# A change to a kernel

A Trainium2 kernel in Tile for eight cores. Each change is traced through the code before it is run; then its result is given, and at the end why.

## The inputs

From the reference program:

~~~python
D_MODEL = 1024
BATCH = 1
SEQ = 512
DEPTH = 1
CHUNK = 64
MIX_WIDTH = D_MODEL
A_HEADS = 8
A_KV_HEADS = 2
A_HEAD_DIM = 64
A_WIDTH = A_HEADS * A_HEAD_DIM
WINDOW = 128
WINDOW_CHUNKS = max(1, round(WINDOW / CHUNK))
B_HEADS = 4
B_KEY_DIM = 128
B_VAL_DIM = 128
B_WIDTH = B_HEADS * B_VAL_DIM
ROPE_BASE = 10000.0
GN_EPS = 1e-5
REL_BUCKETS = 32
REL_MAX_DIST = 128
N_GROUPS = 4
EXPERTS_PER_GROUP = 4
N_EXPERTS = N_GROUPS * EXPERTS_PER_GROUP
TOP_K_IN_GROUP = 2
D_EXPERT = 512
RMS_EPS = 1e-6
IN_SPLITS = [A_WIDTH, A_KV_HEADS * A_HEAD_DIM, A_KV_HEADS * A_HEAD_DIM,
             B_HEADS * B_KEY_DIM, B_HEADS * B_KEY_DIM, B_WIDTH, B_WIDTH]
IN_COLS = sum(IN_SPLITS)
kernel_name = "hymba_swa_sink_retention_hier_moe"
_drawn_inputs = setup_float32
def setup_float32(seed: int = 0) -> dict:
    key = jax.random.key(0)
    ks = jax.random.split(key, 17)
    f = jnp.float32
    nrm = lambda k, shape, s: jax.random.normal(k, shape, f) * s
    return {
        "x": nrm(ks[0], (BATCH, SEQ, D_MODEL), 1.0),
        "norm1_g": 1.0 + nrm(ks[1], (DEPTH, D_MODEL), 0.01),
        "w_in": nrm(ks[2], (DEPTH, D_MODEL, IN_COLS), D_MODEL ** -0.5),
        "attn_sinks": nrm(ks[3], (DEPTH, A_HEADS), 0.5),
        "rel_bias": nrm(ks[4], (REL_BUCKETS, A_HEADS), 0.5),
        "ret_gn_g": 1.0 + nrm(ks[5], (DEPTH, B_WIDTH), 0.01),
        "w_out": nrm(ks[6], (DEPTH, MIX_WIDTH, D_MODEL), MIX_WIDTH ** -0.5),
        "norm2_g": 1.0 + nrm(ks[7], (DEPTH, D_MODEL), 0.01),
        "router_group_w": nrm(ks[8], (DEPTH, D_MODEL, N_GROUPS), D_MODEL ** -0.5),
        "router_group_b": nrm(ks[9], (DEPTH, N_GROUPS), 0.01),
        "router_expert_w": nrm(ks[10], (DEPTH, D_MODEL, N_EXPERTS), D_MODEL ** -0.5),
        "router_expert_b": nrm(ks[11], (DEPTH, N_EXPERTS), 0.01),
        "w_gate": nrm(ks[12], (DEPTH, N_EXPERTS, D_MODEL, D_EXPERT), D_MODEL ** -0.5),
        "w_up": nrm(ks[13], (DEPTH, N_EXPERTS, D_MODEL, D_EXPERT), D_MODEL ** -0.5),
        "w_down": nrm(ks[14], (DEPTH, N_EXPERTS, D_EXPERT, D_MODEL), D_EXPERT ** -0.5),
        "final_norm_g": 1.0 + nrm(ks[15], (D_MODEL,), 0.01),
    }
def setup_float32(seed=0):
    import zlib
    import numpy as np
    out = dict(_drawn_inputs(seed))
    spreads = {}
    factors = {'norm1_g': 3.044,
     'attn_sinks': 64.0,
     'ret_gn_g': 5.344,
     'norm2_g': 4.455,
     'router_group_b': 36.768,
     'router_expert_b': 16.765,
     'final_norm_g': 32.846}
    for name, (base, spread) in spreads.items():
        noise = np.random.default_rng([zlib.crc32(name.encode()), seed]).standard_normal(out[name].shape)
        drawn = base * np.exp(spread * noise) if base else spread * noise
        out[name] = __import__('jax').numpy.asarray(drawn.astype(out[name].dtype))
    for name, factor in factors.items():
        out[name] = (out[name] * factor).astype(out[name].dtype)
    return out
def setup_inputs():
    return {k: jnp.asarray(v).astype(jnp.bfloat16) for k, v in setup_float32(0).items()}
~~~

## The kernel

This version passes the check below. Parts that the changes do not touch are left out, as marked.

~~~python
import math
import numpy as np
from concourse import mybir
import concourse.bass as bass
F32 = mybir.dt.float32
BF = mybir.dt.bfloat16
I32 = mybir.dt.int32
ALU = mybir.AluOpType
ACT = mybir.ActivationFunctionType
AX = mybir.AxisListType
CORES = ("core_a", "core_b", "hbm")
CAP = 96
ROWS = 16
G8 = [list(range(8))]
def input_shard_spec():
    return {
        "w_gate": (None, CORES, None, None),
        "w_up": (None, CORES, None, None),
        "w_down": (None, CORES, None, None),
    }
def _bucket(rel):
    n = np.abs(rel)
    large = 8 + (
        np.log(np.maximum(n, 1).astype(np.float32) / np.float32(8))
        / np.float32(math.log(16))
        * np.float32(8)
    ).astype(np.int32)
    large = np.minimum(large, 15)
    return np.where(rel > 0, 16, 0) + np.where(n < 8, n, large)
def _tables():
    import ml_dtypes
    bf = ml_dtypes.bfloat16
    t = {}
    inv = (10000.0 ** (-np.arange(64, dtype=np.float32) / np.float32(64))).astype(np.float32)
    ang = (np.arange(512, dtype=np.float32)[:, None] * inv[None]).astype(np.float32)
    cos, sin = np.cos(ang.astype(np.float64)), np.sin(ang.astype(np.float64))
    half_tab = np.concatenate([cos, -sin, sin], axis=1).astype(np.float32)
    m = np.arange(128)[:, None]
    n = np.arange(128)[None, :]
    rot = np.stack([half_tab[256 * (c % 2) : 256 * (c % 2) + 256].reshape(2, 128, 192).transpose(1, 0, 2) for c in range(8)])
    dec = np.zeros((4, 128, 128), np.float32)
    col = np.zeros((8, 128, 7), np.float32)
    for c in range(8):
        h, half = c // 2, c % 2
# ... lines 45 to 48 left out
        col[c, :, 1] = g**-256.0
        col[c, :, 2] = 16 * (np.arange(128) // 16)
        for i in range(2):
            loc = 128 * i + np.arange(128.0)
            col[c, :, 3 + i] = g ** (255.0 - loc)
            col[c, :, 5 + i] = g ** (loc + 1.0) * 128.0**-0.5
    t["rot"] = rot
    t["dec"] = dec
    t["col"] = col
    rel = np.arange(-191, 128)
    t["onehot"] = (np.arange(32)[:, None] == _bucket(rel)[None, :]).astype(bf)
    q = 127 - np.arange(128)[:, None]
    cc = np.arange(192)[None, :]
    jw = cc - 64 * (q // 64)
    amask = np.zeros((2, 128, 2, 192), np.float32)
    amask[:] = np.where((jw >= 0) & (jw < 128), 0.0, -1e30)[None, :, None, :]
    amask[0, :, 0, 0:64] = -1e30
    t["amask"] = amask.astype(bf)
    p = np.arange(128)
    c32 = np.zeros((128, 256), np.float32)
    c32[:, 0:128] = np.eye(128)
    c32[:, 128:192] = p[:, None] % 64 == np.arange(64)[None, :]
    c32[:, 192:256] = 1.0
    t["c32"] = c32
    t["ij"] = np.concatenate([np.eye(128), np.eye(128)[::-1]], axis=1).astype(bf)
    cb = np.zeros((128, 960), np.float32)
    same = p[:, None] // 16 == p[None, :] // 16
    cb[:, 0:128] = same & (p[:, None] < p[None, :])
    cb[:, 768:896] = same
    q64 = np.arange(64)
    cb[0:64, 896:960] = (q64[:, None] // 32 == q64[None, :] // 32) & (q64[:, None] < q64[None, :])
    cb[:, 128:256] = p[:, None] < p[None, :]
    cb[:, 256:384] = 1.0
    cb[:, 384:512] = p[None, :]
    for a in range(4):
        for b in range(16):
            cb[np.arange(8) * 16 + b, 512 + a * 64 + a * 16 + b] = 1.0
    t["cb"] = cb.astype(bf)
    return t
def kernel(tc, ins, outs):
    nc = tc.nc
    pid = nc.partition_id()
    T = {k: nc.inline_tensor(v, name="tab_" + k) for k, v in _tables().items()}
    scr = nc.dram_tensor("bias_scratch", [8 * 319], BF, kind="Internal")
# ... lines 93 to 95 left out
    V, S, P, PE = nc.vector, nc.scalar, nc.gpsimd, nc.tensor
    from contextlib import ExitStack
    with ExitStack() as es:
        cp = es.enter_context(tc.sbuf_pool(name="cp", bufs=1))
        wp = es.enter_context(tc.sbuf_pool(name="wp", bufs=2))
        def T1(shape, dt, name, tag=None):
            return cp.tile(shape, dt, name=name, tag=tag or name)
        def after(inst, other, sync=False):
            kind = mybir.DependencyClass.Sync if sync else mybir.DependencyClass.NoSync
            name = other if isinstance(other, str) else other.ins.name
            tc.add_manual_dep(inst.ins, name, mybir.DependencyInfo(kind, mybir.DependencyReason.DATA), reason="order")
        half = pid % 2
        duo = pid // 2
        def pinned(eng):
            last = [None]
            class Pin:
                def __getattr__(self, op):
                    f = getattr(eng, op)
                    def call(*args, **kw):
                        inst = f(*args, **kw)
                        if last[0] is not None:
                            after(inst, last[0])
                        last[0] = inst
                        return inst
                    return call
            return Pin()
        PE, V, S, P = pinned(nc.tensor), pinned(nc.vector), pinned(nc.scalar), pinned(nc.gpsimd)
        ij = T1([128, 256], BF, "ij")
        xt = T1([128, 3, 1024], BF, "xt", "s0")
        g8 = [T1([8, 128], BF, f"g8{i}") for i in range(2)]
        oh = T1([32, 319], BF, "oh")
        rb = T1([32, 8], BF, "rb")
        nc.sync.dma_start(out=xt[:, 1, :], in_=x[bass.ds(256 * half, 128), :])
        nc.sync.dma_start(out=xt[0:64, 0, :], in_=x[bass.ds(192 * half, 64), :])
        nc.scalar.dma_start(out=ij[:], in_=T["ij"][:, :])
        for i, name in enumerate(("norm1_g", "norm2_g")):
            nc.scalar.dma_start(out=g8[i][:], in_=ins[name][0].rearrange("(k p) -> k p", p=128))
        nc.scalar.dma_start(out=oh[:], in_=T["onehot"][:, :])
        nc.scalar.dma_start(out=rb[:], in_=ins["rel_bias"][:, :])
        nc.sync.dma_start(out=xt[:, 2, :], in_=x[bass.ds(256 * half + 128, 128), :])
        win = T1([128, 8, 768], BF, "win", "s3")
        wv = w_in.rearrange("(k p) c -> p k c", p=128)
        def load_win(src, dst, n):
            return nc.sync.dma_start(out=win[:, :, dst : dst + n], in_=wv[:, :, bass.ds(src, n)])
        rot = T1([128, 2, 192], F32, "rot")
        load_win(1280 + 128 * duo, 0, 128)
        load_win(1792 + 128 * duo, 128, 128)
        nc.sync.dma_start(out=rot[:], in_=T["rot"][bass.ds(pid, 1)].rearrange("o p t c -> (o p) t c"))
        c32 = T1([128, 256], F32, "c32")
        nc.sync.dma_start(out=c32[:], in_=T["c32"][:, :])
        load_win(768 + 128 * duo, 256, 128)
        load_win(2304 + 128 * duo, 640, 128)
        load_win(512 + 64 * (pid // 4), 512, 64)
        load_win(640 + 64 * (pid // 4), 576, 64)
        load_qa = load_win(128 * duo, 384, 128)
        ident = c32[:, 0:128]
        col = T1([128, 7], F32, "col")
        nc.gpsimd.dma_start(out=col[:], in_=T["col"][bass.ds(pid, 1)].rearrange("o p c -> (o p) c"))
        sinkb = T1([128, 2], BF, "sinkb")
        nc.gpsimd.dma_start(out=sinkb[:], in_=ins["attn_sinks"][0:1, bass.ds(2 * duo, 2)].partition_broadcast(128))
        dec = T1([128, 128], F32, "dec")
        nc.gpsimd.dma_start(out=dec[:], in_=T["dec"][bass.ds(duo, 1)].rearrange("o m n -> (o m) n"))
        gnb = T1([128, 128], BF, "gnb")
        nc.gpsimd.dma_start(out=gnb[:], in_=ins["ret_gn_g"][0:1, bass.ds(128 * duo, 128)].partition_broadcast(128))
        amask = T1([128, 2, 192], BF, "amask")
        nc.gpsimd.dma_start(out=amask[:], in_=T["amask"][bass.ds(half, 1)].rearrange("o p t c -> (o p) t c"))
        identb = ij[:, 0:128]
        mhalf = T1([128, 4], F32, "mhalf")
        V.memset(mhalf[:], -0.5)
        def rsqrt(o, i, eps):
            V.tensor_scalar(o, i, eps, None, ALU.add)
            return P.tensor_tensor(o, o, mhalf[0 : o.shape[0], 0 : o.shape[1]], ALU.pow)
        def prsqrt(o, i, eps):
            P.tensor_scalar(o, i, eps, None, ALU.add)
            return P.tensor_tensor(o, o, mhalf[0 : o.shape[0], 0 : o.shape[1]], ALU.pow)
        fp_ctx = tc.psum_pool(name="fp", bufs=4)
        fp = fp_ctx.__enter__()
        pj_ctx = tc.psum_pool(name="pjp", bufs=4)
        pjp = pj_ctx.__enter__()
        def PS(shape, name, dt=F32):
            return fp.tile(shape, dt, name=name, tag="a")
        def PJ(name):
            return pjp.tile([128, 512], F32, name=name, tag="pj")
# ... lines 179 to 184 left out
        def idle(n):
            for _ in range(n):
                PE.matmul(wps[:], lhsT=zt[:, 0:128], rhs=zt[:], start=True, stop=True)
        idle(4)
        g12 = T1([128, 16], F32, "g12")
# ... lines 190 to 196 left out
        fps = PS([2, 319], "fps")
        PE.matmul(fps[:], lhsT=rbd[:], rhs=oh[:], start=True, stop=True)
        fsb = T1([2, 319], BF, "fsb")
        S.activation(fsb[:], fps[:], ACT.Copy, scale=8.0)
        hk = T1([128, 2, 192], BF, "hk")
        for h in range(2):
# ... lines 203 to 207 left out
        junk = wp.tile([128, 1024], BF, name="junk")
        V.scalar_tensor_tensor(junk[:], xt[:, 1, :], 1.0, xt[:, 1, :], ALU.mult, ALU.mult, accum_out=ssq[:, 1:2])
        junk = wp.tile([128, 1024], BF, name="junk")
        V.scalar_tensor_tensor(junk[:], xt[:, 2, :], 1.0, xt[:, 2, :], ALU.mult, ALU.mult, accum_out=ssq[:, 2:3])
        xh = T1([128, 8, 320], BF, "xh", "s1")
        xl = T1([128, 8, 320], BF, "xl", "s2")
        toks = (slice(0, 64), slice(64, 192), slice(192, 320))
        pk = [PJ("pk0"), PJ("pk1")]
        def part(out, t, k, c0, c1):
            for n, src in enumerate((xh, xl)):
                PE.matmul(out, lhsT=src[:, k, toks[t]], rhs=win[:, k, c0:c1], start=k == 0 and n == 0, stop=k == 7 and n == 1)
        def proj(out, t, c0, c1):
            for k in range(8):
                part(out, t, k, c0, c1)
        def turned(k):
            tp = PS([128, 320], "tp")
            ks_ = slice(128 * k, 128 * k + 128)
            PE.matmul(tp[:, 64:192], lhsT=xt[:, 1, ks_], rhs=identb, start=True, stop=True)
            PE.matmul(tp[:, 0:64], lhsT=xt[:, 0, ks_], rhs=identb[:, 0:64], start=True, stop=True)
            PE.matmul(tp[:, 192:320], lhsT=xt[:, 2, ks_], rhs=identb, start=True, stop=True)
            S.activation(xh[:, k, :], tp[:], ACT.Copy, scale=g1[:, k : k + 1])
            V.scalar_tensor_tensor(xl[:, k, :], tp[:], g1[:, k : k + 1], xh[:, k, :], ALU.mult, ALU.subtract)
        for k in range(3):
# ... lines 231 to 241 left out
        junk = wp.tile([128, 1024], BF, name="junk")
        S.activation(junk[0:64], xt[0:64, 0, :], ACT.Square, accum_out=ssq[0:64, 0:1])
        dg = T1([128, 320], F32, "dg")
        for t in range(2):
# ... lines 246 to 256 left out
        def rotate(dst, src, r, tab):
            ta = wp.tile([128, 128], F32, name="ta")
            tb = wp.tile([128, 128], F32, name="tb")
            V.scalar_tensor_tensor(
                ta[:].rearrange("p (u c) -> p u c", u=2), src.rearrange("p (u c) -> p u c", u=2), r,
                tab[:, 0:64].unsqueeze(1).to_broadcast([128, 2, 64]), ALU.mult, ALU.mult,
            )
            V.scalar_tensor_tensor(tb[:, 0:64], src[:, 64:128], r, tab[:, 64:128], ALU.mult, ALU.mult)
            V.scalar_tensor_tensor(tb[:, 64:128], src[:, 0:64], r, tab[:, 128:192], ALU.mult, ALU.mult)
            V.tensor_tensor(dst, ta[:], tb[:], ALU.add)
        for t in range(2):
            r = rs1[:, t + 1 : t + 2]
            rotate(rk[:, t, :], pk[t][:, 0:128], rkq[:, t : t + 1], rot[:, t, :])
            pv = PJ("pv")
            proj(pv[:, 0:128], t + 1, 128, 256)
            S.activation(vt[:, t, :], pv[:, 0:128], ACT.Copy, scale=r)
        prsqrt(rs1[0:64, 0:1], ssq[0:64, 0:1], 1024e-6)
        P.tensor_scalar(dg[0:64, toks[0]], identb[0:64, 0:64], rs1[0:64, 0:1], None, ALU.mult)
# ... lines 275 to 279 left out
        lst0 = PS([128, 128], "lst0")
        PE.matmul(lst0[:], lhsT=rk[:, 0, :], rhs=vt[:, 0, :], start=True, stop=True)
        l0g = T1([128, 128], F32, "l0g")
        S.activation(l0g[:], lst0[:], ACT.Copy, scale=col[:, 1:2])
        rall = T1([128, 8, 128], F32, "rall", "s4")
        ag = tc.collective(replica_groups=G8, shared_outs=[rall[:]], sems=1)
        cc = ag.__enter__()
        inc = cc.remote_dma_broadcast_einops(rall[:], lsum[:], remote_sem=cc.sems[0], repeat="R p f -> S p R f")
        trig_state = cc.last_trigger.ins.name
        cc.wait_inc(cc.sems[0], inc, acquire=[rall[:]])
        ag.__exit__(None, None, None)
        SP = pinned(nc.sync)
        after(load_qa, trig_state, True)
        late = []
        def later(out, in_):
            i = SP.dma_start(out=out, in_=in_)
            after(i, load_qa)
            late.append(i)
# ... lines 298 to 300 left out
        rbb = T1([64, 20], BF, "rbb")
        cb = T1([128, 960], BF, "cb")
        gfb = T1([64, 512], BF, "gfb")
        gfv = ins["final_norm_g"].rearrange("(h d) -> h d", h=2)
# ... lines 305 to 309 left out
        def load_wo(k):
            later(wo[:, k : k + 2], wov[:, k : k + 2])
        load_wo(4)
        load_wo(6)
        for t in range(2):
            for hf in range(2):
                p0 = 32 * t + 16 * hf
                later(xo[p0 : p0 + 16, :], x[bass.ds(256 * hf + 128 * t + 16 * pid, 16), :])
        load_wo(0)
        later(rwb[:, :, 0:4], ins["router_group_w"][0].rearrange("(k p) e -> p k e", p=128))
        later(rwb[:, :, 4:20], ins["router_expert_w"][0].rearrange("(k p) e -> p k e", p=128))
        later(cb[:], T["cb"][:, :])
        load_wo(2)
        later(rbb[:, 0:4], ins["router_group_b"][0:1, :].partition_broadcast(64))
# ... lines 324 to 327 left out
        def load_moe(e, w, src, n):
            v = ins[src][0, e].rearrange("(k p) f -> p k f", p=128)
            for q in range(2):
                later(w[:, e, n * q : n * q + n], v[:, n * q : n * q + n])
# ... lines 332 to 336 left out
        def ret_query(t):
            pq = PJ("pq")
            proj(pq[:, 0:128], t + 1, 256, 384)
            rotate(rq[:, t, :], pq[:, 0:128], rkq[:, 2 + t : 3 + t], rot[:, t, :])
# ... lines 341 to 345 left out
        for t in range(2):
            P.tensor_tensor(hm[:, t], hk[:], amask[:, t, :].unsqueeze(1).to_broadcast([128, 2, 192]), ALU.add)
        nsink = T1([128, 2], F32, "nsink")
        P.tensor_scalar(nsink[:], sinkb[:], -1.0, None, ALU.mult)
        ptl = [T1([128, 2, 256], F32, f"pt{t}") for t in range(2)]
        rr = T1([128, 2, 128], F32, "rr")
        P.tensor_scalar(rr[:, 0, :], rall[:, bass.ds(2 * duo, 1), :].rearrange("p o f -> p (o f)"), col[:, 0:1], None, ALU.mult)
        P.tensor_tensor(rr[:, 1, :], l0g[:], rr[:, 0, :], ALU.add)
        P.memset(ptl[1][:, :, 0:64], 0.0)
        def to_T(dst, src):
            tt = PS([128, 128], "tt")
            PE.transpose(tt[:], src, ident)
            S.copy(dst, tt[:])
        sds, zbs, sms, pts, vgs = [], [], [], [], []
        def att_scores(t):
            c = slice(128 * t, 128 * t + 128)
            sa = [PS([128, 192], f"sa{h}") for h in range(2)]
            for h in range(2):
                PE.matmul(sa[h][:], lhsT=ij[:, 128:256], rhs=hm[:, t, h], start=True, stop=False)
            for h in range(2):
                hp_ = slice(64 * h, 64 * h + 64)
                PE.matmul(sa[h][:], lhsT=aqT[hp_, c], rhs=(ak2 if h else kv)[hp_, 128 * t : 128 * t + 192], start=False, stop=True)
            return sa
        def ret_scores(t):
            sp_ = PJ("sps")[:, 0:128]
            PE.matmul(sp_, lhsT=kT[:, t, :], rhs=qT[:, t, :], start=True, stop=True)
            sd = T1([128, 128], F32, f"sd{t}")
            V.tensor_tensor(sd[:], sp_, dec[:], ALU.mult)
            sds.append(sd)
        def softmax(t, sa):
            sm = T1([128, 16], F32, f"sm{t}")
            for h in range(2):
                V.tensor_reduce(sm[:, h : h + 1], sa[h][:], AX.X, ALU.max)
            V.scalar_tensor_tensor(sm[:, 2:4], sm[:, 0:2], -0.125, nsink[:], ALU.mult, ALU.min)
            for h in range(2):
                S.activation(ptl[t][:, h, 64:256], sa[h][:], ACT.Exp, bias=sm[:, 2 + h : 3 + h], scale=0.125, accum_out=sm[:, 4 + h : 5 + h])
            V.tensor_tensor(sm[:, 6:8], sm[:, 2:4], nsink[:], ALU.subtract)
            S.activation(sm[:, 8:10], sm[:, 6:8], ACT.Exp)
            sms.append(sm)
        def prob_turn(t):
            k0 = 64 if t == 0 else 0
            pT = [PS([128, 2, 128], f"pT{i}") for i in range(2)]
            for h in range(2):
                PE.transpose(pT[0][0 : 128 - k0, h, :], ptl[t][:, h, k0:128], ident)
            for h in range(2):
                PE.transpose(pT[1][:, h, :], ptl[t][:, h, 128:256], ident)
            return pT
        def prob_copy(t, pT):
            kk = 64 if t == 0 else 128
            sm = sms[t]
            pTs = T1([128, 2, 2, 128], F32, f"pTs{t}")
            S.copy(pTs[0:kk, 0], pT[0][0:kk])
            V.tensor_copy(pTs[:, 1], pT[1][:])
            V.tensor_tensor(sm[:, 10:12], sm[:, 4:6], sm[:, 8:10], ALU.add)
            V.reciprocal(sm[:, 12:14], sm[:, 10:12])
            pts.append(pTs)
        def gate(t):
            vg = PJ("vg")
            proj(vg[:, 0:128], t + 1, 640, 768)
            vgs.append(vg)
        ops = []
        def ret_out_mm(t):
            o_ps = PJ("ops")[:, 0:128]
            PE.matmul(o_ps, lhsT=sds[t][:], rhs=vt[:, t, :], start=True, stop=False)
            PE.matmul(o_ps, lhsT=qT[:, t, :], rhs=rr[:, t, :], start=False, stop=True)
            ops.append(o_ps)
# ... lines 412 to 414 left out
        def ret_stat():
            for t in range(2):
                V.bn_stats(st[:, t], ops[t])
                V.bn_aggr(mv[:, t], st[:, t])
            prsqrt(rv[:], mv[:, :, 1], 1e-5)
        def ret_gate(t):
            th = T1([128, 128], F32, f"th{t}")
            S.activation(th[:], vgs[t][:, 0:128], ACT.Tanh, scale=rh[:, t : t + 1])
            gt = T1([128, 128], F32, f"gt{t}")
            V.scalar_tensor_tensor(gt[:], vgs[t][:, 0:128], rs1[:, t + 1 : t + 2], gn[:], ALU.mult, ALU.mult)
            V.scalar_tensor_tensor(th[:], th[:], 1.0, gt[:], ALU.add, ALU.mult)
            return th, gt
        def ret_mul(t, th, gt):
            V.scalar_tensor_tensor(gt[:], ops[t], mv[:, t, 0:1], th[:], ALU.subtract, ALU.mult)
        def ret_snd(t, gt):
            S.activation(snd[:, 1, t, :], gt[:], ACT.Copy, scale=rv[:, t : t + 1])
        def att_out(t):
            ya = PS([128, 2, 64], "ya")
            kk = 128 if t else 64
            for h in range(2):
                PE.matmul(ya[:, h, :], lhsT=pts[t][0:kk, 0, h, :], rhs=va[0:kk, t, :], start=True, stop=False)
                PE.matmul(ya[:, h, :], lhsT=pts[t][:, 1, h, :], rhs=va[:, t + 1, :], start=False, stop=True)
            for h in range(2):
                S.activation(snd[:, 0, t, 64 * h : 64 * h + 64], ya[:, h, :], ACT.Copy, scale=sms[t][:, 12 + h : 13 + h])
        aqk = [None, None]
        def queries(t):
            aqk[t] = PJ("aqk")
            feature_major(aqk[t][:, 0:128], 384, 64 + 128 * t, 192 + 128 * t)
            V.tensor_tensor(aqT[:, 128 * t : 128 * t + 128], aqk[t][:, 0:128], rbc[:, 64 + 128 * t : 192 + 128 * t], ALU.mult)
        def feature_major(out, w0, c0, c1):
            for k in range(8):
                for n, src in enumerate((xh, xl)):
                    PE.matmul(out, lhsT=win[:, k, w0 : w0 + 128], rhs=src[:, k, c0:c1], start=k == 0 and n == 0, stop=k == 7 and n == 1)
        def keys_values(t):
            c0, c1 = (0, 192) if t == 0 else (192, 320)
            p = aqk[t][:, 128 : 128 + c1 - c0]
            feature_major(p, 512, c0, c1)
            V.tensor_tensor(kv[:, c0:c1], p, rbc[:, c0:c1], ALU.mult)
            P.tensor_copy(ak2[64:128, c0:c1], kv[0:64, c0:c1])
        def deliver(sem, b, t):
            inc = cc.remote_dma_broadcast_einops(
                rcv[:, b, t], snd[:, b, t], remote_sem=cc.sems[sem], rearrange="R (S b) f -> S (R b) f", sizes={"b": 16}
            )
            cc.wait_inc(cc.sems[sem], inc, acquire=[rcv[:, b, t]])
            return cc.last_trigger.ins.name
        va_pss = []
        def values():
            va_ps = PJ("vaps")[:, 0:192].rearrange("p (t c) -> p t c", t=3)
            for t in range(3):
                PE.transpose(va_ps[0 : 64 if t == 0 else 128, t, :], kv[64:128, toks[t]], c32[64:128, 128:192])
            va_pss.append(va_ps)
        def copy_values():
            va_ps = va_pss[0]
            S.copy(va[0:64, 0, :], va_ps[0:64, 0, :])
            S.copy(va[:, 1:3, :], va_ps[:, 1:3, :])
# ... lines 470 to 503 left out
        ag = tc.collective(replica_groups=G8, shared_outs=[rcv[:]], sems=4)
        cc = ag.__enter__()
        x1p = []
        def opened(g):
            x1p.append(PJ("x1p"))
            p = x1p[g][:, 0:128].rearrange("p (d c) -> p d c", d=2)
            PE.matmul(x1p[g][:], lhsT=zt[:, 0:128], rhs=zt[:], start=True, stop=False)
            for dd in range(2):
                PE.matmul(p[:, dd], lhsT=xo[:, col_of(g, dd)], rhs=identb[:, 0:64], start=False, stop=False)
        def col_of(g, dd):
            return slice(128 * (2 * g + dd), 128 * (2 * g + dd) + 128)
        mm = T1([128, 8, 2, 64], BF, "mm")
        mT = [None, None]
        def turn_mixed(b):
            mT[b] = PS([128, 2, 128], "mT")
            for t in range(2):
                PE.transpose(mT[b][:, t, :], rcv[:, b, t, :], ident)
        def split_mixed(b):
            src = mT[b][:].rearrange("p t (j c) -> p t j c", c=32)
            hi = mm[:, 4 * b : 4 * b + 4, 0].rearrange("p k (t c) -> p t k c", t=2)
            lo = mm[:, 4 * b : 4 * b + 4, 1].rearrange("p k (t c) -> p t k c", t=2)
            S.copy(hi, src)
            V.tensor_tensor(lo, src, hi, ALU.subtract)
# ... lines 527 to 530 left out
        def mixed_by(g, b):
            p = x1p[g][:, 0:128].rearrange("p (d c) -> p d c", d=2)
            for dd in range(2):
                for kk in range(4 * b, 4 * b + 4):
                    for n in range(2):
                        PE.matmul(
                            p[:, dd], lhsT=wo[:, kk, col_of(g, dd)], rhs=mm[:, kk, n], start=False,
                            stop=b == 0 and dd == 1 and kk == 3 and n == 1,
                        )
# ... lines 540 to 565 left out
        def take(g):
            V.tensor_copy(x1T[:, 2 * g : 2 * g + 2], x1ps[g])
            return S.activation(sq[:, 2 * g : 2 * g + 2], x1T[:, 2 * g : 2 * g + 2], ACT.Square)
        def weigh(g):
            ds_ = slice(2 * g, 2 * g + 2)
            V.tensor_tensor(x1g[:, ds_], x1T[:, ds_], g2[:, ds_].unsqueeze(2).to_broadcast([128, 2, 64]), ALU.mult)
        def turn_back(g):
            for d in range(2 * g, 2 * g + 2):
                c = 128 * (d % 4)
                PE.transpose(ptps[g // 2][:, c : c + 128], x1g[:, d, :], identb)
        def logits(g):
            for d in range(2 * g, 2 * g + 2):
                PE.matmul(ss_ps, lhsT=sq[:, d, :], rhs=cb[:, 256:257], start=d == 0, stop=d == 7)
            for d in range(2 * g, 2 * g + 2):
                i = PE.matmul(lg_ps, lhsT=x1T[:, d, :], rhs=rw[:, d, :], start=d == 0, stop=d == 7)
            return i
        for g in range(3):
            mixed_by(g, 0)
# ... lines 584 to 595 left out
        turn_back(3)
        last_lg = PE.matmul(x1p[0][0:1, 0:1], lhsT=zt[:, 0:1], rhs=zt[:, 0:1], start=True, stop=True)
        rt = T1([64, 16], F32, "rt")
        V.tensor_scalar(rt[:, 1:2], ss_ps, 1024e-6, None, ALU.add)
        S.copy(pay[:, 512:1024], ptps[1][:])
        pj_ctx.__exit__(None, None, None)
        fp_ctx.__exit__(None, None, None)
        ps = es.enter_context(tc.psum_pool(name="ps", bufs=4, reuse_waits="tile"))
        pb = es.enter_context(tc.psum_pool(name="pb", bufs=2, reuse_waits="tile"))
        PE, V, S, P = nc.tensor, nc.vector, nc.scalar, nc.gpsimd
        def warm(n, behind, lhsT=None):
            w = ps.tile([128, 512], F32, name="warm", tag="a")
            lhsT = identb if lhsT is None else lhsT
            for _ in range(n):
                i = PE.matmul(w[0 : lhsT.shape[1], :], lhsT=lhsT, rhs=cb[0 : lhsT.shape[0], 0:512], start=True, stop=True)
                if behind is not None:
                    after(i, behind)
        P.tensor_tensor(rt[:, 1:2], rt[:, 1:2], mhalf[0:64, 0:1], ALU.pow)
        al = T1([128, 2, 4, 512], BF, "al", "s2")
        al2 = T1([128, 4, 20], F32, "al2")
        pay2 = T1([64, 20], F32, "pay2")
        P.memset(pay2[:], 0.0)
        ag = tc.collective(replica_groups=G8, shared_outs=[al[:], al2[:]], sems=3)
        cc = ag.__enter__()
        for hf in range(2):
            inc0 = cc.remote_dma_broadcast_einops(
                al[:, hf], pay[:, 512 * hf : 512 * hf + 512], remote_sem=cc.sems[hf], repeat="R (a b) c -> S (R b) a c", sizes={"b": 16}
            )
        trig_x1 = cc.last_trigger.ins.name
        lg = T1([64, 20], F32, "lg")
        RV = pinned(nc.vector)
        RV.scalar_tensor_tensor(lg[:], lg_ps, rt[:, 1:2], rbias[:], ALU.mult, ALU.add)
        rtb = T1([64, 1], BF, "rtb")
        P.tensor_copy(rtb[:], rt[:, 1:2])
# ... lines 630 to 635 left out
        RV.tensor_tensor(
            em[:].rearrange("p (g e) -> p g e", g=4), lg[:, 4:20].rearrange("p (g e) -> p g e", g=4),
            pen[:].unsqueeze(2).to_broadcast([64, 4, 4]), ALU.add,
        )
        eg = T1([64, 4], F32, "eg")
        i_eg = S.activation(eg[:], lg[:, 0:4], ACT.Exp, bias=rt[:, 3:4], accum_out=rt[:, 4:5])
        after(i_eg, last_sq)
        v8 = T1([64, 8], F32, "v8")
# ... lines 644 to 651 left out
        exm = T1([64, 16], F32, "exm")
        RV.scalar_tensor_tensor(exm[:], em[:], v8[:, 1:2], ex[:], ALU.is_ge, ALU.mult, accum_out=rt[:, 6:7])
        RV.reciprocal(rt[:, 7:8], rt[:, 6:7])
        RV.tensor_scalar(pay2[:, 0:16], exm[:], rt[:, 7:8], rt[:, 8:9], ALU.mult, ALU.mult)
        inc1 = cc.remote_dma_broadcast_einops(
            al2[:], pay2[:], remote_sem=cc.sems[2], repeat="R (a b) c -> S (R b) a c", sizes={"b": 16}
        )
        trig_r = cc.last_trigger.ins.name
        for hf in range(2):
            cc.wait_inc(cc.sems[hf], inc0, acquire=[al[:, hf]])
        cc.wait_inc(cc.sems[2], inc1, acquire=[al2[:]])
        ag.__exit__(None, None, None)
        for i, d in enumerate(late):
            if i >= 2:
                after(d, trig_mix if i < 5 else trig_r, True)
        S.activation(rt[:, 9:10], ex[:, 0:1], ACT.Silu)
        x1t = pb.tile([64, 1024], F32, name="x1t", tag="pj")
# ... lines 669 to 673 left out
        after(i_x1b, last_ex)
        gf = T1([64, 512], F32, "gf", "rot")
        after(S.activation(gf[:], gfb[:], ACT.Copy, scale=32.0), i_x1b)
        warm(10, i)
        mk = T1([128, 4, 2], BF, "mk")
        V.tensor_scalar(mk[:], al2[:, :, bass.ds(2 * pid, 2)], 0.0, None, ALU.is_gt)
        cwb = T1([128, 4, 2], BF, "cwb")
        P.tensor_copy(cwb[:], al2[:, :, bass.ds(2 * pid, 2)])
        pos_ps = ps.tile([128, 4, 2], F32, name="posps", tag="a")
        PE.matmul(pos_ps[:], lhsT=cb[:, 128:256], rhs=mk[:], start=True, stop=False)
        for s in range(3):
            n = 3 - s
            PE.matmul(
                pos_ps[:, s + 1 : 4, :], lhsT=cb[:, 256:384], rhs=mk[:, s : s + 1, :].to_broadcast([128, n, 2]), start=False, stop=s == 2
            )
        pm = T1([128, 4, 2], F32, "pm")
        V.tensor_scalar(pm[:], mk[:], -4096.0, 4096.0, ALU.mult, ALU.add)
        V.tensor_tensor(pm[:], pm[:], pos_ps[:], ALU.add)
        mp = es.enter_context(tc.sbuf_pool(name="mp", bufs=1))
        PE, V, S, P = pinned(nc.tensor), pinned(nc.vector), pinned(nc.scalar), pinned(nc.gpsimd)
        def select(base, C, pool):
            sel = pool.tile([128, 4, 2, C], BF, name="sel")
            pmb = pm
            if base:
                pmb = pool.tile([128, 4, 2], F32, name="pmb")
                V.tensor_scalar(pmb[:], pm[:], float(-base), None, ALU.add)
            for e in range(2):
                for a in range(4):
                    V.tensor_scalar(sel[:, a, e, :], cb[:, 384 : 384 + C], pmb[:, a, e : e + 1], al2[:, a, 16:17], ALU.is_equal, ALU.mult)
            return sel, pmb
        def gather(sel, C, pool):
            hg = pool.tile([128, 2, 8, C], BF, name="hg")
            for e in range(2):
                for q in range(2):
                    hp = ps.tile([128, 4, C], F32, name="hp", tag="a")
# ... lines 709 to 713 left out
                    if q:
                        V.tensor_copy(hg[:, e, 4:8, :], hp[:])
                    else:
                        S.copy(hg[:, e, 0:4, :], hp[:])
            return hg
        def hidden(e, hg, C, pool):
            gu = pb.tile([128, 2, 4, 128], F32, name="gu", tag="pj")
            for i, w in enumerate((wg, wu)):
                for f in range(4):
                    for k in range(8):
                        PE.matmul(
                            gu[:, i, f, 0:C], lhsT=w[:, e, k, 128 * f : 128 * f + 128], rhs=hg[:, e, k, :], start=k == 0, stop=k == 7
                        )
            sg = pool.tile([128, 4, C], BF, name=f"sg{e}")
            S.activation(sg[:], gu[:, 0, :, 0:C], ACT.Silu)
            ac = pool.tile([128, 4, C], BF, name=f"ac{e}")
            V.tensor_tensor(ac[:], gu[:, 1, :, 0:C], sg[:], ALU.mult)
            return ac
        def down(e, h, yp, ac):
            for f in range(4):
                PE.matmul(yp[:], lhsT=ac[:, f, :], rhs=wd[:, e, f, 512 * h : 512 * h + 512], start=f == 0, stop=f == 3)
# ... lines 735 to 738 left out
        mkp = mk16[:].rearrange("p a (r e) -> p a r e", e=2)
        P.tensor_tensor(mu16[:], mkp[:, :, :, 0], mkp[:, :, :, 1], ALU.add)
        P.tensor_scalar(mu16[:], mu16[:], 1.0, None, ALU.min)
        mu = T1([128, 4], BF, "mu")
        P.tensor_tensor(mu[:], mk[:, :, 0], mk[:, :, 1], ALU.add)
        P.tensor_scalar(mu[:], mu[:], 1.0, None, ALU.min)
        rid = T1([128, 4], F32, "rid")
        P.tensor_scalar(rid[:], mu[:], -4096.0, 4096.0, ALU.mult, ALU.add)
        own = T1([64, 8], F32, "own")
        ownb = T1([64, 8], BF, "ownb")
        pv = pay2[:, 0:16].rearrange("p (r e) -> p r e", e=2)
        P.tensor_tensor(own[:], pv[:, :, 0], pv[:, :, 1], ALU.add)
        P.tensor_scalar(ownb[:], own[:], 0.0, None, ALU.is_gt)
        P.tensor_scalar(own[:], ownb[:], -4096.0, 4096.0, ALU.mult, ALU.add)
        w = ps.tile([128, 512], F32, name="warm", tag="a")
        for _ in range(3):
            PE.matmul(w[:], lhsT=identb, rhs=cb[:, 0:512], start=True, stop=True)
        hg = gather(sel, CAP, mp)
        rk_ps = ps.tile([128, 48], F32, name="rkps", tag="a")
        ru, rn, ro = rk_ps[:, 0:4], rk_ps[:, 16:32], rk_ps[0:64, 32:40]
        PE.matmul(ru, lhsT=cb[:, 0:128], rhs=mu[:], start=True, stop=False)
        for t in range(2):
            PE.matmul(ru[:, 2 * t + 1 : 2 * t + 2], lhsT=cb[:, 768:896], rhs=mu[:, 2 * t : 2 * t + 1], start=False, stop=t == 1)
        for t in range(2):
            for a in range(2):
                PE.matmul(rn[:, 8 * t : 8 * t + 8], lhsT=cb[:, 768:896], rhs=mu16[:, 2 * t + a, :], start=a == 0, stop=a == 1)
        PE.matmul(ro, lhsT=cb[0:64, 896:960], rhs=ownb[:], start=True, stop=True)
        V.scalar_tensor_tensor(rid[:], ru, col[:, 2:3], rid[:], ALU.add, ALU.add)
        V.tensor_tensor(own[:], own[:], ro, ALU.add)
        over = T1([128, 16], BF, "over")
        V.tensor_scalar(over[:], rn, float(ROWS), 1024.0, ALU.is_gt, ALU.mult)
        D = T1([128, 4, 128], BF, "D")
        for a in range(4):
            P.tensor_scalar(D[:, a, :], cb[:, 384:512], rid[:, a : a + 1], None, ALU.is_equal)
        cm = T1([64, 8, 16], BF, "cm")
        V.tensor_tensor(
            cm[:], own[:].unsqueeze(2).to_broadcast([64, 8, 16]), cb[0:64, 384:400].unsqueeze(1).to_broadcast([64, 8, 16]), ALU.is_equal
        )
        acs = [hidden(0, hg, CAP, mp)]
        cnt_ps = ps.tile([128, 32], F32, name="cntps", tag="a")
        for a in range(4):
            PE.matmul(cnt_ps[:, 0:16], lhsT=cb[:, 256:384], rhs=mk16[:, a, :], start=a == 0, stop=a == 3)
        PE.matmul(cnt_ps[:, 16:32], lhsT=cb[:, 256:384], rhs=over[:], start=True, stop=True)
        cnt = T1([128, 1], I32, "cnt")
        V.tensor_reduce(cnt[:], cnt_ps[:], AX.X, ALU.max)
        ws_ps = ps.tile([CAP, 2], F32, name="wsps", tag="a")
        for e in range(2):
            for a in range(4):
                PE.matmul(ws_ps[:, e : e + 1], lhsT=sel[:, a, e, :], rhs=cwb[:, a, e : e + 1], start=a == 0, stop=a == 3)
        wsl = T1([CAP, 2], F32, "wsl")
        V.tensor_copy(wsl[:], ws_ps[:])
        sc_ps = ps.tile([CAP, 2, 2, 128], F32, name="scps", tag="a")
        for e in range(2):
            for t in range(2):
                for a in range(2):
                    PE.matmul(sc_ps[:, e, t, :], lhsT=sel[:, 2 * t + a, e, :], rhs=D[:, 2 * t + a, :], start=a == 0, stop=a == 1)
        sc = mp.tile([CAP, 2, 2, 128], BF, name="sc")
        V.tensor_copy(sc[:], sc_ps[:])
        ct_ps = ps.tile([128, 64], BF, name="ctps", tag="a")
        PE.transpose(ct_ps[:], cm[:].rearrange("p r b -> p (r b)"), identb[0:64, 0:64])
        ct = T1([128, 64], BF, "ct")
        V.tensor_copy(ct[:], ct_ps[:])
        acs.append(hidden(1, hg, CAP, mp))
        ys = mp.tile([CAP, 2, 2, 512], BF, name="ys")
        for e in range(2):
            for h in range(2):
                yp = ps.tile([CAP, 512], F32, name="yp", tag="a")
                down(e, h, yp, acs[e])
                if h:
                    V.tensor_scalar(ys[:, e, 1], yp[:], wsl[:, e : e + 1], None, ALU.mult)
                else:
                    S.activation(ys[:, e, 0], yp[:], ACT.Copy, scale=wsl[:, e : e + 1])
        Y = T1([128, 2, 1024], BF, "Y", "s4")
        for t in range(2):
            for h in range(2):
                yo = ps.tile([128, 512], F32, name="yo", tag="a")
                for e in range(2):
                    PE.matmul(yo[:], lhsT=sc[:, e, t, :], rhs=ys[:, e, h], start=e == 0, stop=e == 1)
                if h:
                    V.tensor_copy(Y[:, t, 512:1024], yo[:])
                else:
                    S.copy(Y[:, t, 0:512], yo[:])
        ov = out.rearrange("(u t p) d -> p t u d", p=128, u=2)
        def finish(t, cc, sems, terms, oa, rf, of, ob, fr):
            zp = ps.tile([64, 512], F32, name="zp", tag="a")
            for h in range(2):
                z = zp[32 * h : 32 * h + 32, :]
                PE.matmul(z, lhsT=identb[0:64, 32 * t : 32 * t + 32], rhs=x1b[:, 512 * h : 512 * h + 512], start=True, stop=False)
                for i, (w, y) in enumerate(terms(h)):
                    PE.matmul(z, lhsT=w, rhs=y, start=False, stop=i == len(terms(h)) - 1)
            junk = wp.tile([128, 1024], BF, name="junk")
            S.activation(junk[0:64, 0:512], zp[:], ACT.Square, accum_out=fr[:, t, 0:1])
            V.tensor_tensor(ob[:, t], zp[:], gf[:], ALU.mult)
            sizes = {"h": 2, "b": 16}
            inc_r = cc.remote_dma_broadcast_einops(
                rf[:, t, 0:4], fr[:, t, 0:1], remote_sem=sems[0], repeat="R (h a b) c -> S (R b) (h a c)", sizes=sizes
            )
            inc_o = cc.remote_dma_broadcast_einops(oa[:, t], ob[:, t], remote_sem=sems[1], repeat="R (h a b) c -> S (R b) (h a) c", sizes=sizes)
            cc.wait_inc(sems[0], inc_r, acquire=[rf[:, t, 0:4]])
            cc.wait_inc(sems[1], inc_o, acquire=[oa[:, t]])
        def store(t, oa, rf, of):
            r2 = T1([128, 2], F32, f"r2{t}")
            P.tensor_scalar(r2[:], rf[:, t, 0:2], 1024e-6, None, ALU.add)
            P.tensor_tensor(r2[:], r2[:], rf[:, t, 2:4], ALU.add)
            P.tensor_tensor(r2[:], r2[:], mhalf[:, 0:2], ALU.pow)
            for a in range(2):
                for h in range(2):
                    if a and h:
                        S.activation(of[:, t, a, h], oa[:, t, 2 * h + a], ACT.Copy, scale=r2[:, a : a + 1])
                    else:
                        V.tensor_scalar(of[:, t, a, h], oa[:, t, 2 * h + a], r2[:, a : a + 1], None, ALU.mult)
                nc.sync.dma_start(out=ov[:, t, a, :], in_=of[:, t, a].rearrange("p h c -> p (h c)"))
        def last_tiles(n):
            oa = T1([128, 2, 4, 512], BF, f"oa{n}", "s3")
            rf = T1([128, 2, 16], F32, f"rf{n}", "rf")
            of = T1([128, 2, 2, 2, 512], BF, f"of{n}", "s0")
            ob = T1([64, 2, 512], BF, f"ob{n}", "pt1")
            fr = T1([64, 2, 16], F32, f"fr{n}", "fr")
            return oa, rf, of, ob, fr
        yr = T1([128, 2, 1024], BF, "yr", "s1")
        tiles = last_tiles(0)
        ag = tc.collective(replica_groups=G8, shared_outs=[yr[:], tiles[0][:], tiles[1][:]], sems=6)
        cc = ag.__enter__()
        for t in range(2):
            inc = cc.remote_dma_broadcast_einops(yr[:, t], Y[:, t], remote_sem=cc.sems[t], rearrange="R (S b) c -> S (R b) c", sizes={"b": 16})
        for t in range(2):
            cc.wait_inc(cc.sems[t], inc, acquire=[yr[:, t]])
        for t in range(2):
            finish(t, cc, cc.sems[2 + 2 * t : 4 + 2 * t], lambda h: [(ct[:, 32 * t : 32 * t + 32], yr[:, t, 512 * h : 512 * h + 512])], *tiles)
        ag.__exit__(None, None, None)
        for t in range(2):
            store(t, *tiles[:3])
        PE, V, S, P = nc.tensor, nc.vector, nc.scalar, nc.gpsimd
        nmax = nc.values_load(cnt[0:1, 0:1], min_val=0, max_val=1 << 20)
        with tc.If(nmax > CAP):
            Yov = T1([128, 2, 4, 512], BF, "Yov", "wo")
            cw = T1([128, 4, 2], F32, "cw")
            with tc.sbuf_pool(name="mo", bufs=1) as mo:
                P.tensor_copy(cw[:], al2[:, :, bass.ds(2 * pid, 2)])
                for _ in range(2):
                    P.tensor_tensor(cw[:], cw[:], al2[:, :, 16:17].to_broadcast([128, 4, 2]), ALU.mult)
                def block(b):
                    C = 128
                    sel, pmb = select(b, C, mo)
                    selw = mo.tile([128, 4, 2, C], BF, name="selw")
                    for e in range(2):
                        for a in range(4):
                            P.tensor_scalar(selw[:, a, e, :], cb[:, 384 : 384 + C], pmb[:, a, e : e + 1], cw[:, a, e : e + 1], ALU.is_equal, ALU.mult)
                    hg = gather(sel, C, mo)
                    acs = [hidden(e, hg, C, mo) for e in range(2)]
                    scp = ps.tile([C, 2, 4, 128], BF, name="scp", tag="a")
# ... lines 890 to 892 left out
                    scd = mo.tile([C, 2, 4, 128], BF, name="scd")
                    V.tensor_copy(scd[:], scp[:])
                    yd = mo.tile([C, 2, 2, 512], BF, name="yd")
                    for e in range(2):
                        for h in range(2):
                            yp = ps.tile([C, 512], F32, name="yp", tag="a")
                            down(e, h, yp, acs[e])
                            V.tensor_copy(yd[:, e, h], yp[:])
                    for h in range(2):
                        for a in range(4):
                            yo = ps.tile([128, 512], F32, name="yo", tag="a")
                            for e in range(2):
                                PE.matmul(yo[:], lhsT=scd[:, e, a, :], rhs=yd[:, e, h], start=e == 0, stop=e == 1)
                            if b:
                                V.tensor_tensor(Yov[:, h, a], yo[:], Yov[:, h, a], ALU.add)
                            else:
                                V.tensor_copy(Yov[:, h, a], yo[:])
                    if b + C < 512:
                        with tc.If(nmax > b + C):
                            block(b + C)
                block(0)
            yr2 = T1([128, 2, 4, 512], BF, "yr2", "s1")
            with tc.collective(replica_groups=G8, shared_outs=[yr2[:]], sems=2) as cc:
                for h in range(2):
                    inc = cc.remote_dma_broadcast_einops(
                        yr2[:, h], Yov[:, h], remote_sem=cc.sems[h], rearrange="R (S b) a c -> S (R b) a c", sizes={"b": 16}
                    )
                for h in range(2):
                    cc.wait_inc(cc.sems[h], inc, acquire=[yr2[:, h]])
            tiles = last_tiles(1)
            ag = tc.collective(replica_groups=G8, shared_outs=[tiles[0][:], tiles[1][:]], sems=4)
            cc = ag.__enter__()
            for t in range(2):
                finish(
                    t, cc, cc.sems[2 * t : 2 * t + 2],
                    lambda h: [(cb[:, 512 + 64 * a + 32 * t : 544 + 64 * a + 32 * t], yr2[:, h, a, :]) for a in (2 * t, 2 * t + 1)], *tiles,
                )
            ag.__exit__(None, None, None)
            for t in range(2):
                store(t, *tiles[:3])
~~~

## The check

Each version is built for the chip and then run in the instruction-level simulator with its race detector on. The run must end, and the outputs must be finite and agree with the reference within bounds. A version can fail by a data race, a semaphore race, a deadlock, NaN or inf, wrong values, a read of memory that it has not written, or a refusal by the build. The simulator fills memory that was never written with NaN and refuses most reads of bytes that still belong to an earlier tile. Tile gives a tile its slot at its first write; tiles of one tag take their slots in the order in which the code first writes them, while other ready work may be reordered; a deadlock over slots is found when the kernel is built.

## Change 1, to the kernel above

~~~diff
--- before.py
+++ after.py
@@ -2,6 +2,7 @@
 import numpy as np
 from concourse import mybir
 import concourse.bass as bass
+from concourse.replica_groups import get_cc_xor_peer_info
 F32 = mybir.dt.float32
 BF = mybir.dt.bfloat16
 I32 = mybir.dt.int32
@@ -65,10 +66,11 @@
     amask[0, :, 0, 0:64] = -1e30
     t["amask"] = amask.astype(bf)
     p = np.arange(128)
-    c32 = np.zeros((128, 256), np.float32)
+    c32 = np.zeros((128, 320), np.float32)
     c32[:, 0:128] = np.eye(128)
     c32[:, 128:192] = p[:, None] % 64 == np.arange(64)[None, :]
     c32[:, 192:256] = 1.0
+    c32[:, 256:320] = p[:, None] % 32 == np.arange(64)[None, :] % 32
     t["c32"] = c32
     t["ij"] = np.concatenate([np.eye(128), np.eye(128)[::-1]], axis=1).astype(bf)
     cb = np.zeros((128, 960), np.float32)
@@ -141,7 +143,7 @@
         load_win(1280 + 128 * duo, 0, 128)
         load_win(1792 + 128 * duo, 128, 128)
         nc.sync.dma_start(out=rot[:], in_=T["rot"][bass.ds(pid, 1)].rearrange("o p t c -> (o p) t c"))
-        c32 = T1([128, 256], F32, "c32")
+        c32 = T1([128, 320], F32, "c32")
         nc.sync.dma_start(out=c32[:], in_=T["c32"][:, :])
         load_win(768 + 128 * duo, 256, 128)
         load_win(2304 + 128 * duo, 640, 128)
@@ -818,56 +820,56 @@
                     V.tensor_copy(Y[:, t, 512:1024], yo[:])
                 else:
                     S.copy(Y[:, t, 0:512], yo[:])
-        ov = out.rearrange("(u t p) d -> p t u d", p=128, u=2)
-        def finish(t, cc, sems, terms, oa, rf, of, ob, fr):
+        ov = out.rearrange("(a t r b) (h c) -> t h a b r c", a=2, t=2, r=8, h=2)
+        def finish(t, terms, ob):
             zp = ps.tile([64, 512], F32, name="zp", tag="a")
+            nf = ps.tile([64, 1], F32, name="nf", tag="a")
             for h in range(2):
                 z = zp[32 * h : 32 * h + 32, :]
                 PE.matmul(z, lhsT=identb[0:64, 32 * t : 32 * t + 32], rhs=x1b[:, 512 * h : 512 * h + 512], start=True, stop=False)
                 for i, (w, y) in enumerate(terms(h)):
                     PE.matmul(z, lhsT=w, rhs=y, start=False, stop=i == len(terms(h)) - 1)
             junk = wp.tile([128, 1024], BF, name="junk")
-            S.activation(junk[0:64, 0:512], zp[:], ACT.Square, accum_out=fr[:, t, 0:1])
-            V.tensor_tensor(ob[:, t], zp[:], gf[:], ALU.mult)
-            sizes = {"h": 2, "b": 16}
-            inc_r = cc.remote_dma_broadcast_einops(
-                rf[:, t, 0:4], fr[:, t, 0:1], remote_sem=sems[0], repeat="R (h a b) c -> S (R b) (h a c)", sizes=sizes
-            )
-            inc_o = cc.remote_dma_broadcast_einops(oa[:, t], ob[:, t], remote_sem=sems[1], repeat="R (h a b) c -> S (R b) (h a) c", sizes=sizes)
-            cc.wait_inc(sems[0], inc_r, acquire=[rf[:, t, 0:4]])
-            cc.wait_inc(sems[1], inc_o, acquire=[oa[:, t]])
-        def store(t, oa, rf, of):
-            r2 = T1([128, 2], F32, f"r2{t}")
-            P.tensor_scalar(r2[:], rf[:, t, 0:2], 1024e-6, None, ALU.add)
-            P.tensor_tensor(r2[:], r2[:], rf[:, t, 2:4], ALU.add)
-            P.tensor_tensor(r2[:], r2[:], mhalf[:, 0:2], ALU.pow)
-            for a in range(2):
-                for h in range(2):
-                    if a and h:
-                        S.activation(of[:, t, a, h], oa[:, t, 2 * h + a], ACT.Copy, scale=r2[:, a : a + 1])
-                    else:
-                        V.tensor_scalar(of[:, t, a, h], oa[:, t, 2 * h + a], r2[:, a : a + 1], None, ALU.mult)
-                nc.sync.dma_start(out=ov[:, t, a, :], in_=of[:, t, a].rearrange("p h c -> p (h c)"))
-        def last_tiles(n):
-            oa = T1([128, 2, 4, 512], BF, f"oa{n}", "s3")
-            rf = T1([128, 2, 16], F32, f"rf{n}", "rf")
-            of = T1([128, 2, 2, 2, 512], BF, f"of{n}", "s0")
-            ob = T1([64, 2, 512], BF, f"ob{n}", "pt1")
-            fr = T1([64, 2, 16], F32, f"fr{n}", "fr")
-            return oa, rf, of, ob, fr
+            fr = T1([64, 16], F32, f"fr{t}")
+            S.activation(junk[0:64, 0:512], zp[:], ACT.Square, accum_out=fr[:, 0:1])
+            PE.matmul(nf[:], lhsT=c32[0:64, 256:320], rhs=fr[:, 0:1], start=True, stop=True)
+            V.tensor_scalar(fr[:, 8:9], nf[:], 1024e-6, None, ALU.add)
+            P.tensor_tensor(fr[:, 8:9], fr[:, 8:9], mhalf[0:64, 0:1], ALU.pow)
+            V.scalar_tensor_tensor(ob[:, t], zp[:], fr[:, 8:9], gf[:], ALU.mult, ALU.mult)
+        def store(t, oa):
+            for h in range(2):
+                for a in range(2):
+                    p0 = 32 * h + 16 * a
+                    (nc.scalar if h else nc.sync).dma_start(out=ov[t, h, a], in_=oa[p0 : p0 + 16, t])
+        def last_tiles():
+            return T1([64, 2, 8, 512], BF, "oa", "s3"), T1([64, 2, 512], BF, "ob", "pt1")
         yr = T1([128, 2, 1024], BF, "yr", "s1")
-        tiles = last_tiles(0)
-        ag = tc.collective(replica_groups=G8, shared_outs=[yr[:], tiles[0][:], tiles[1][:]], sems=6)
+        oa, ob = last_tiles()
+        ag = tc.collective(replica_groups=G8, shared_outs=[yr[:], oa[:]], sems=4)
         cc = ag.__enter__()
         for t in range(2):
             inc = cc.remote_dma_broadcast_einops(yr[:, t], Y[:, t], remote_sem=cc.sems[t], rearrange="R (S b) c -> S (R b) c", sizes={"b": 16})
         for t in range(2):
             cc.wait_inc(cc.sems[t], inc, acquire=[yr[:, t]])
         for t in range(2):
-            finish(t, cc, cc.sems[2 + 2 * t : 4 + 2 * t], lambda h: [(ct[:, 32 * t : 32 * t + 32], yr[:, t, 512 * h : 512 * h + 512])], *tiles)
+            finish(t, lambda h: [(ct[:, 32 * t : 32 * t + 32], yr[:, t, 512 * h : 512 * h + 512])], ob)
+            for arm in tc.SwitchCoreId([mybir.EngineType.Pool]):
+                rank = arm.logical % 8
+                if rank:
+                    peer = get_cc_xor_peer_info(arm.logical, rank, node_id_4=arm.node_id_4)
+                    cc.remote_dma(
+                        oa[:, t, rank], ob[:, t], remote_sem=cc.sems[2 + t], pid=peer.peer_pid, routing_id=peer.peer_routing_id,
+                        dma_engine_mask=peer.peer_dma_mask,
+                    )
+                else:
+                    n = 0
+                    for r in range(1, 8):
+                        n += bin(get_cc_xor_peer_info(arm.logical + r, r, node_id_4=arm.node_id_4).peer_dma_mask).count("1")
+                    cc.wait_inc(cc.sems[2 + t], n, acquire=[oa[:, t]])
+            V.tensor_copy(oa[:, t, 0], ob[:, t])
         ag.__exit__(None, None, None)
         for t in range(2):
-            store(t, *tiles[:3])
+            store(t, oa)
         PE, V, S, P = nc.tensor, nc.vector, nc.scalar, nc.gpsimd
         nmax = nc.values_load(cnt[0:1, 0:1], min_val=0, max_val=1 << 20)
         with tc.If(nmax > CAP):
@@ -919,14 +921,13 @@
                     )
                 for h in range(2):
                     cc.wait_inc(cc.sems[h], inc, acquire=[yr2[:, h]])
-            tiles = last_tiles(1)
-            ag = tc.collective(replica_groups=G8, shared_outs=[tiles[0][:], tiles[1][:]], sems=4)
-            cc = ag.__enter__()
+            oa, ob = last_tiles()
             for t in range(2):
-                finish(
-                    t, cc, cc.sems[2 * t : 2 * t + 2],
-                    lambda h: [(cb[:, 512 + 64 * a + 32 * t : 544 + 64 * a + 32 * t], yr2[:, h, a, :]) for a in (2 * t, 2 * t + 1)], *tiles,
-                )
-            ag.__exit__(None, None, None)
+                finish(t, lambda h: [(cb[:, 512 + 64 * a + 32 * t : 544 + 64 * a + 32 * t], yr2[:, h, a, :]) for a in (2 * t, 2 * t + 1)], ob)
+            with tc.collective(replica_groups=G8, shared_outs=[oa[:]], sems=2) as cc:
+                for t in range(2):
+                    inc = cc.remote_dma_broadcast_einops(oa[:, t], ob[:, t], remote_sem=cc.sems[t], repeat="R p c -> S p R c")
+                for t in range(2):
+                    cc.wait_inc(cc.sems[t], inc, acquire=[oa[:, t]])
             for t in range(2):
-                store(t, *tiles[:3])
+                store(t, oa)
~~~

### Trace

1. Hunks in order.
 a. Import of `get_cc_xor_peer_info`.
 b. `c32` grows from 256 to 320 fp32 columns. The new block 256:320 is 1 where `p % 32 == j % 32`.
 c. The `c32` tile widens to match, by 256 bytes per partition.
 d. `ov` is now indexed t, h, a, b, r, c. `finish` gains a PSUM tile `nf` (tag "a" of `ps`) and normalises before sending. `fr` becomes `fr0`/`fr1`, while `rf`, `of` and `r2` go.
 e. `store` sends `oa` straight to DRAM. `oa` is [64, 2, 8, 512] on tag "s3", and `ob` stays on "pt1".
 f. The main path has sems=4 instead of 6, and its two broadcasts per t become a per-core switch on Pool with `cc.remote_dma` and `cc.wait_inc`. `V.tensor_copy` fills slot 0.
 g. The overflow path runs `finish` first, then one broadcast collective.

2. Hunks a to c. `c32` is loaded by one DMA from `T["c32"][:, :]`, and both sides are 320 wide. Existing users read 0:128 and 128:192, which keep their contents. The new block is read as `c32[0:64, 256:320]`, a [64, 64] stationary operand in fp32. For output row j it picks rows j%32 and j%32+32, both below 64. This closes.

3. Hunk d, the arithmetic. `zp` row 32h + i holds half h of token row i, so `fr[:, 0:1]` holds half sums of squares. The matmul adds both halves and writes the sum to both rows. 1024e-6 is added and the power -0.5 taken. `gf` carries the factor 32, so the result is x·32/sqrt(sum + 1024e-6)·g, which is the RMS form. The previous code took the same power after adding two half sums. Pool reads `fr` and `mhalf`, both in SBUF, and only VectorE reads `nf` and `zp`. `V.scalar_tensor_tensor(ob[:, t], zp[:], fr[:, 8:9], gf[:], ...)` has one PSUM tensor, so the limit of one PSUM tensor input holds. Column 0 of `fr` is written by `accum_out` and column 8 by VectorE, each before its read. The values are right.

4. PSUM slots. Tag "a" has four. First writes go zp(0), nf(0), zp(1), nf(1). zp(0)'s last reader is the VectorE multiply of t=0, and that needs nf(0), the next tile in order. No tile waits for one written later, even in the overflow path. The matmul into `nf` is one complete start/stop group in its own tile, so no other group's accumulation bits are cleared. No cycle and no bank sharing appear.

5. Hunk e, the output indices. `ov[t, h, a]` is [16, 8, 512]: b, r, c, with token 256a + 128t + 16r + b. `xo` loads rows `p0 = 32 * t + 16 * hf` from `256 * hf + 128 * t + 16 * pid`. Row 32h + 16a + b of the block sent by core r is therefore token 256a + 128t + 16r + b, half h. `oa[p0 : p0 + 16, t]` is also [16, 8, 512]. This is right provided that slot r holds core r's block, on the core that stores.

6. Who writes slots of `oa` in the main path? The switch gives each core its arm, and `rank = arm.logical % 8`. Traced by core:
 - Core 0: rank 0, the else arm. It sums the mask bit counts for r = 1 to 7 and waits on `cc.sems[2 + t]`. It sends nothing.
 - Core 1: rank 1, peer 1 xor 1 = 0. It sends `ob[:, t]` into slot 1 of core 0.
 - Core 3: rank 3, peer 3 xor 3 = 0, into slot 3 of core 0.
 - Core 7: rank 7, peer 7 xor 7 = 0, into slot 7 of core 0.
 There is no loop over peers in the sending arm: one core makes one remote DMA per t. The else arm's call `get_cc_xor_peer_info(arm.logical + r, r, ...)` confirms the reading, since it enumerates the seven senders toward core 0. This is a gather to one core, where the removed code broadcast to all eight.

7. Does core 0 come out right? Its slots 1 to 7 arrive with seven senders' increments, and slot 0 comes from `V.tensor_copy(oa[:, t, 0], ob[:, t])`. The count is the sum over the same mask function that the senders use. sems[2] and sems[3] are separate for t=0 and t=1, so the two trips cannot fill each other's count. The remote writes go to slots 1 to 7 and the local copy to slot 0, disjoint bytes. Core 0 holds the full result.

8. What do cores 1 to 7 store? `for t in range(2): store(t, oa)` stands outside the switch and any condition, so it runs on every core, and `oa[p0 : p0 + 16, t]` covers all eight slots. On core 3 the only write into `oa[:, t]` is the copy to slot 0. Nobody sends to core 3, and its arm has no wait. Slots 1 to 7 are 7·512·2 = 7168 bytes per partition per t, with no writer. Does another line fill them first? `yr` is a different tile on "s1". The overflow broadcast writes a later `oa`, and only if `nmax > CAP`; its stores come after the first ones. No printed line fills these slots.

9. What lies in those bytes? `oa` has tag "s3", and `win` ([128, 8, 768] bf16, 12288 bytes per partition) used that slot. `oa` spans 2·8·512·2 = 16384 bytes. On core 3, t=0 slots 1 to 7 are bytes 1024 to 8191, inside `win`'s range, so they keep an earlier tile's data (perhaps of another unseen "s3" tile). Slot 0 of core 3 also holds core 3's own block, though `store` puts it where core 0's rows belong. Could declaring `shared_outs=[..., oa[:]]` give the bytes to `oa` without a write? The printed code shows only `acquire` in the rank 0 arm. The Trainium skill does not say. Even then the bytes would be stale or unwritten, so the output of cores 1 to 7 could not be right.

10. Remaining places. Removed waits were those on `rf` and `oa` on every core; core 0 keeps one for `oa`, the others have none. The overflow path uses `repeat="R p c -> S p R c"`, putting core R's block in slot R on every core: correct. `oa` there takes the "s3" slot after the first stores, an order Tile makes. Space: "s3" may grow by up to 4096 bytes over `win`, while `of` (8192 bytes on "s0", against 6144 for `xt`) and the `rf` tiles leave. The total cannot be formed from printed lines.

11. Weighing. Arithmetic, slots, indices and semaphores hold on core 0. Cores 1 to 7 read seven of eight slots of `oa` with no writer, on every schedule, and at t=0 those bytes last belonged to another "s3" tile. The first expected event is the refusal of the `store` DMA's read on such a core. If the read were allowed, wrong values or NaN in those cores' outputs would follow. A pass would need both the read to be tolerated and only core 0's output to be compared. The forecast is a read of another tile's data.

Verdict before the run: it reads memory that it has not written, or goes out of bounds (chance of passing: 23 in 100).

### Result

The version read memory that it had not written, or went out of bounds.

~~~text
concourse.bass_interp.WorkerFailure: Worker process crashed during simulation: 2 (exit code 1), 3 (exit code 1), 4 (exit code 1), 5 (exit code 1), 6 (exit code 1), 7 (exit code 1), 8 (exit code 1)
Worker 2 raised RuntimeError: Attempt to read data for sbuf tensor oa_1325 (id: 134) accessed memory that's potentially conflicting with
- win_121 (line 104, id: 12)
(The other workers' errors are in this exception's `raised`, and on stderr.)
~~~

## Trying a fix

Steps 6, 8 and 9 found this. Workers 2 to 8 are cores 1 to 7; only core 0 receives slots 1 to 7, yet all store `oa`, here over `win_121`. Every storing core can be given all eight blocks, as the overflow broadcast supplies.

~~~diff
--- before.py
+++ after.py
@@ -854,18 +854,6 @@
         for t in range(2):
             finish(t, lambda h: [(ct[:, 32 * t : 32 * t + 32], yr[:, t, 512 * h : 512 * h + 512])], ob)
-            for arm in tc.SwitchCoreId([mybir.EngineType.Pool]):
-                rank = arm.logical % 8
-                if rank:
-                    peer = get_cc_xor_peer_info(arm.logical, rank, node_id_4=arm.node_id_4)
-                    cc.remote_dma(
-                        oa[:, t, rank], ob[:, t], remote_sem=cc.sems[2 + t], pid=peer.peer_pid, routing_id=peer.peer_routing_id,
-                        dma_engine_mask=peer.peer_dma_mask,
-                    )
-                else:
-                    n = 0
-                    for r in range(1, 8):
-                        n += bin(get_cc_xor_peer_info(arm.logical + r, r, node_id_4=arm.node_id_4).peer_dma_mask).count("1")
-                    cc.wait_inc(cc.sems[2 + t], n, acquire=[oa[:, t]])
-            V.tensor_copy(oa[:, t, 0], ob[:, t])
+            inc = cc.remote_dma_broadcast_einops(oa[:, t], ob[:, t], remote_sem=cc.sems[2 + t], repeat="R p c -> S p R c")
+            cc.wait_inc(cc.sems[2 + t], inc, acquire=[oa[:, t]])
         ag.__exit__(None, None, None)
         for t in range(2):
~~~

Each core now pushes its normalised block into slot R of `oa` everywhere, and each store waits for all senders' count on its own semaphore, so no slot stays unwritten. Normalising before the send and storing straight from `oa` remain. The tiles and their space are unchanged. The risks are a fault in the new store order or in the overflow path, both hidden until now; both are built like passing code, so a pass is likely. Chance of passing: 84 in 100.

The patched version passed the check.

The pass confirms that the broadcast form builds and that each core's `oa` is written before `store` reads it; the patched version was not run on a chip. The patch cures the fault. It gives up the change's gather to one core and its per-core switch, but keeps normalising before the send and storing straight from `oa`. The import of `get_cc_xor_peer_info` is left unused. Nothing printed shows whether `nmax > CAP` holds for these inputs, so the pass need not have exercised the overflow path. That only core 0 received slots 1 to 7 rests on the unprinted helper's peer arithmetic.

## Why change 1 failed

The check decides the case: it refuses most reads of bytes that still belong to an earlier tile, this one among them. Before the change, two broadcasts per `t` wrote the received `rf` and `oa` blocks on every core, and each core's stores waited through `acquire`. Declaring `oa` in `shared_outs` wrote nothing.

On a chip the old read would likely only fetch stale bytes on those cores, `win`'s among them (not run; for t=1 the slots run past `win`'s 12288 bytes); the gathering core's stores are unaffected.

The trace in hindsight. The forecast was right. Step 8 decided it: `store` runs on every core while seven cores fill only slot 0. The result settles step 9's doubts: the older tile is `win`, and `shared_outs` did not hand over the bytes.

Step 3 is false in "only VectorE reads `nf` and `zp`": `S.activation(junk[0:64, 0:512], zp[:], ACT.Square, ...)` reads `zp` too. Step 10's "the others have none" is false: one program holds all arms, and a dependent after the join waits for the largest announced count, with the join padding the other arms. That supplies counts, not data. Step 6's "waits on" is loose, since `wait_inc` here announces a gain, and later dependents wait for it through `acquire`.

The trace's peer arithmetic was guessed from a helper's name. The verdict does not need that arithmetic: the arms make seven sends per `t` in all, one from each of seven cores, so whatever the peers are, they cannot fill seven slots of `oa` on every core.

To carry over. When a broadcast to all cores becomes a send to one, check every later read that still runs on all cores: on the others, list who writes each slot of the receive tile before that read.
